# Move the expert down-projection weight loads from the sync engine's queue to the GpSimd queue

A Trainium2 kernel in raw Bass, reviewed for correctness before it was run.

## The reference

~~~python
import math
import jax, jax.numpy as jnp
from jax import lax
import numpy as np
D_MODEL = 1024
BATCH = 1
SEQ = 256
DEPTH = 1
N_META = 16
D_SSM = D_MODEL // 2
SSM_GROUP = 16
N_SSM_GROUPS = D_SSM // SSM_GROUP
SSM_STATE = 64
D_CONV = D_MODEL // 2
CONV_WIDTH = 31
N_EXPERTS = 32
TOP_K = 4
D_EXPERT = D_MODEL
SWIGLU_LIMIT = 7.0
SWIGLU_ALPHA = 1.702
RMS_EPS = 1e-6
LN_EPS = 1e-5
DT_MIN = 1e-3
DT_MAX = 1e-1
D_IN_PROJ = D_SSM + 2 * D_CONV + 2 * D_MODEL
kernel_name = "hybrid_s5_conformer_moe_block"
def _rmsnorm(x, g):
    xf = x.astype(jnp.float32)
    y = xf * lax.rsqrt(jnp.mean(xf * xf, axis=-1, keepdims=True) + RMS_EPS)
    return (y * g.astype(jnp.float32)).astype(x.dtype)
def _layernorm(x, g, b):
    xf = x.astype(jnp.float32)
    mu = jnp.mean(xf, axis=-1, keepdims=True)
    var = jnp.mean(jnp.square(xf - mu), axis=-1, keepdims=True)
    y = (xf - mu) * lax.rsqrt(var + LN_EPS)
    return (y * g.astype(jnp.float32) + b.astype(jnp.float32)).astype(x.dtype)
def _ssm_combine(left, right):
    ar_i, ai_i, br_i, bi_i = left
    ar_j, ai_j, br_j, bi_j = right
    return (ar_j * ar_i - ai_j * ai_i,
            ar_j * ai_i + ai_j * ar_i,
            ar_j * br_i - ai_j * bi_i + br_j,
            ar_j * bi_i + ai_j * br_i + bi_j)
def _s5_branch(u, a_re, a_im, log_dt, b_re, b_im, c_re, c_im, d_skip):
    bsz, seq_len, _ = u.shape
    uf = u.astype(jnp.float32).reshape(bsz, seq_len, N_SSM_GROUPS, SSM_GROUP)
    a_re = a_re.astype(jnp.float32)
    a_im = a_im.astype(jnp.float32)
    dt = jnp.exp(log_dt.astype(jnp.float32))[:, None]
    decay = jnp.exp(a_re * dt)
    abar_re = decay * jnp.cos(a_im * dt)
    abar_im = decay * jnp.sin(a_im * dt)
    den = a_re * a_re + a_im * a_im
    nr = abar_re - 1.0
    coef_re = (nr * a_re + abar_im * a_im) / den
    coef_im = (abar_im * a_re - nr * a_im) / den
    bu_re = jnp.einsum('blgh,gph->lbgp', uf, b_re.astype(jnp.float32))
    bu_im = jnp.einsum('blgh,gph->lbgp', uf, b_im.astype(jnp.float32))
    drive_re = coef_re * bu_re - coef_im * bu_im
    drive_im = coef_re * bu_im + coef_im * bu_re
    ar = jnp.broadcast_to(abar_re, (seq_len, 1, N_SSM_GROUPS, SSM_STATE))
    ai = jnp.broadcast_to(abar_im, (seq_len, 1, N_SSM_GROUPS, SSM_STATE))
    _, _, s_re, s_im = lax.associative_scan(_ssm_combine, (ar, ai, drive_re, drive_im), axis=0)
    y = (jnp.einsum('lbgp,ghp->blgh', s_re, c_re.astype(jnp.float32))
         - jnp.einsum('lbgp,ghp->blgh', s_im, c_im.astype(jnp.float32)))
    y = y.reshape(bsz, seq_len, D_SSM) + d_skip.astype(jnp.float32) * u.astype(jnp.float32)
    return y.astype(u.dtype)
def _conformer_branch(conv_in, dw_w, dw_b, ln_g, ln_b, w_conv_out):
    val, gate = jnp.split(conv_in, 2, axis=-1)
    c = val * jax.nn.sigmoid(gate)
    c = lax.conv_general_dilated(
        c, dw_w.astype(c.dtype), window_strides=(1,), padding=[(CONV_WIDTH - 1, 0)],
        dimension_numbers=('NWC', 'WIO', 'NWC'), feature_group_count=D_CONV) + dw_b.astype(c.dtype)
    c = _layernorm(c, ln_g, ln_b)
    c = jax.nn.silu(c)
    return c @ w_conv_out
def _hybrid_mixer(h, w_in, a_re, a_im, log_dt, b_re, b_im, c_re, c_im, d_skip,
                  w_s5_lin, w_s5_gate, dw_w, dw_b, ln_g, ln_b, w_conv_out, w_out):
    z = h @ w_in
    s1 = D_SSM
    s2 = s1 + 2 * D_CONV
    s3 = s2 + D_MODEL
    u_s5, conv_in, gate_a, gate_b = z[..., :s1], z[..., s1:s2], z[..., s2:s3], z[..., s3:]
    ya = jax.nn.gelu(_s5_branch(u_s5, a_re, a_im, log_dt, b_re, b_im, c_re, c_im, d_skip), approximate=False)
    ya = (ya @ w_s5_lin) * jax.nn.sigmoid(ya @ w_s5_gate)
    yb = _conformer_branch(conv_in, dw_w, dw_b, ln_g, ln_b, w_conv_out)
    merged = jax.nn.sigmoid(gate_a) * ya + jax.nn.sigmoid(gate_b) * yb
    return merged @ w_out
def _moe(h, router_w, router_b, w_gate_up, b_gate_up, w_down, b_down):
    bsz, seq_len, d = h.shape
    hf = h.reshape(bsz * seq_len, d)
    logits = (hf @ router_w + router_b).astype(jnp.float32)
    top_val, top_idx = lax.top_k(logits, TOP_K)
    probs = jax.nn.softmax(top_val, axis=-1)
    combine = jnp.sum(jax.nn.one_hot(top_idx, N_EXPERTS, dtype=jnp.float32) * probs[..., None], axis=1)
    combine = combine.astype(h.dtype)
    out = jnp.zeros_like(hf)
    for e in range(N_EXPERTS):
        gu = hf @ w_gate_up[e] + b_gate_up[e]
        g, lin = gu[:, :D_EXPERT], gu[:, D_EXPERT:]
        g = jnp.minimum(g, SWIGLU_LIMIT)
        lin = jnp.clip(lin, -SWIGLU_LIMIT, SWIGLU_LIMIT)
        act = g * jax.nn.sigmoid(SWIGLU_ALPHA * g) * (lin + 1.0)
        out = out + combine[:, e:e + 1] * (act @ w_down[e] + b_down[e])
    return out.reshape(bsz, seq_len, d)
def setup_inputs(seed: int = 0) -> dict:
    key = jax.random.key(seed)
    ks = jax.random.split(key, 32)
    f32 = jnp.float32
    nrm = lambda k, shape, scale: scale * jax.random.normal(k, shape, f32)
    G, P, H = N_SSM_GROUPS, SSM_STATE, SSM_GROUP
    a_im = jnp.broadcast_to(math.pi * jnp.arange(P, dtype=f32), (DEPTH, G, P))
    return {
        "x": jax.random.normal(ks[0], (BATCH, SEQ, D_MODEL), f32),
        "meta_tokens": nrm(ks[1], (N_META, D_MODEL), 1.0),
        "norm_mix_g": 1.0 + nrm(ks[2], (DEPTH, D_MODEL), 0.02),
        "w_in": nrm(ks[3], (DEPTH, D_MODEL, D_IN_PROJ), D_MODEL ** -0.5),
        "ssm_a_re": -0.5 + nrm(ks[4], (DEPTH, G, P), 0.01),
        "ssm_a_im": a_im + nrm(ks[5], (DEPTH, G, P), 0.01),
        "ssm_log_dt": jax.random.uniform(ks[6], (DEPTH, G), f32, math.log(DT_MIN), math.log(DT_MAX)),
        "ssm_b_re": nrm(ks[7], (DEPTH, G, P, H), (2.0 * H) ** -0.5),
        "ssm_b_im": nrm(ks[8], (DEPTH, G, P, H), (2.0 * H) ** -0.5),
        "ssm_c_re": nrm(ks[9], (DEPTH, G, H, P), (2.0 * P) ** -0.5),
        "ssm_c_im": nrm(ks[10], (DEPTH, G, H, P), (2.0 * P) ** -0.5),
        "ssm_d": nrm(ks[11], (DEPTH, D_SSM), 1.0),
        "w_s5_lin": nrm(ks[12], (DEPTH, D_SSM, D_MODEL), D_SSM ** -0.5),
        "w_s5_gate": nrm(ks[13], (DEPTH, D_SSM, D_MODEL), D_SSM ** -0.5),
        "conv_dw_w": nrm(ks[14], (DEPTH, CONV_WIDTH, 1, D_CONV), CONV_WIDTH ** -0.5),
        "conv_dw_b": nrm(ks[15], (DEPTH, D_CONV), 0.02),
        "conv_ln_g": 1.0 + nrm(ks[16], (DEPTH, D_CONV), 0.02),
        "conv_ln_b": nrm(ks[17], (DEPTH, D_CONV), 0.02),
        "w_conv_out": nrm(ks[18], (DEPTH, D_CONV, D_MODEL), D_CONV ** -0.5),
        "w_out": nrm(ks[19], (DEPTH, D_MODEL, D_MODEL), D_MODEL ** -0.5),
        "norm_ffn_g": 1.0 + nrm(ks[20], (DEPTH, D_MODEL), 0.02),
        "router_w": nrm(ks[21], (DEPTH, D_MODEL, N_EXPERTS), D_MODEL ** -0.5),
        "router_b": nrm(ks[22], (DEPTH, N_EXPERTS), 0.01),
        "w_gate_up": nrm(ks[23], (DEPTH, N_EXPERTS, D_MODEL, 2 * D_EXPERT), D_MODEL ** -0.5),
        "b_gate_up": nrm(ks[24], (DEPTH, N_EXPERTS, 2 * D_EXPERT), 0.02),
        "w_down": nrm(ks[25], (DEPTH, N_EXPERTS, D_EXPERT, D_MODEL), D_EXPERT ** -0.5),
        "b_down": nrm(ks[26], (DEPTH, N_EXPERTS, D_MODEL), 0.02),
        "norm_final_g": 1.0 + nrm(ks[27], (D_MODEL,), 0.02),
    }
def reference(x, meta_tokens, norm_mix_g, w_in, ssm_a_re, ssm_a_im, ssm_log_dt, ssm_b_re, ssm_b_im,
              ssm_c_re, ssm_c_im, ssm_d, w_s5_lin, w_s5_gate, conv_dw_w, conv_dw_b, conv_ln_g, conv_ln_b,
              w_conv_out, w_out, norm_ffn_g, router_w, router_b, w_gate_up, b_gate_up, w_down, b_down,
              norm_final_g):
    bsz = x.shape[0]
    meta = jnp.broadcast_to(meta_tokens[None].astype(x.dtype), (bsz, N_META, D_MODEL))
    h = jnp.concatenate([meta, x], axis=1)
    for i in range(DEPTH):
        h = h + _hybrid_mixer(_rmsnorm(h, norm_mix_g[i]), w_in[i], ssm_a_re[i], ssm_a_im[i], ssm_log_dt[i],
                              ssm_b_re[i], ssm_b_im[i], ssm_c_re[i], ssm_c_im[i], ssm_d[i],
                              w_s5_lin[i], w_s5_gate[i], conv_dw_w[i], conv_dw_b[i], conv_ln_g[i], conv_ln_b[i],
                              w_conv_out[i], w_out[i])
        h = h + _moe(_rmsnorm(h, norm_ffn_g[i]), router_w[i], router_b[i], w_gate_up[i], b_gate_up[i],
                     w_down[i], b_down[i])
    return _rmsnorm(h, norm_final_g)[:, N_META:]
_drawn_inputs = setup_inputs
def setup_inputs(seed=0):
    import zlib
    import numpy as np
    out = dict(_drawn_inputs(seed))
    spreads = {}
    factors = {'ssm_a_re': 200.0,
     'conv_ln_g': 2.796,
     'conv_ln_b': 2.812,
     'b_gate_up': 5.378,
     'b_down': 6.191,
     'norm_final_g': 30.673,
     'ssm_a_im': 64.0,
     'ssm_log_dt': 34.8,
     'ssm_b_re': 47.648,
     'ssm_b_im': 48.56,
     'ssm_c_re': 52.68,
     'ssm_c_im': 64.0,
     'router_b': 3.254}
    for name, (base, spread) in spreads.items():
        noise = np.random.default_rng([zlib.crc32(name.encode()), seed]).standard_normal(out[name].shape)
        drawn = base * np.exp(spread * noise) if base else spread * noise
        out[name] = __import__('jax').numpy.asarray(drawn.astype(out[name].dtype))
    for name, factor in factors.items():
        out[name] = (out[name] * factor).astype(out[name].dtype)
    return out
~~~

## The kernel before

This version passed the check below.

Parts that the change does not touch are left out, as marked.

~~~python
from contextlib import ExitStack
import numpy as np
import concourse.bass as bass
from concourse import mybir
F32 = mybir.dt.float32
BF16 = mybir.dt.bfloat16
I32 = mybir.dt.int32
ALU = mybir.AluOpType
ACT = mybir.ActivationFunctionType
AX_X = mybir.AxisListType.X
P = 128
D = 1024
KT = D // P
S = 256
ST = S // P
META = 16
L = S + META
DS = D // 2
MT = DS // P
NB = 16
QB = NB // MT
TAPS = 31
HALO = TAPS - 1 - META
EXP = 32
TOPK = 4
BS = 64
NBLK = EXP + (S * TOPK) // BS - 1
NBC = NBLK + 1
AHEAD = 3
TURNS = 5
EPS_RMS, EPS_LN = 1e-6, 1e-5
LIMIT, ALPHA = 7.0, 1.702
SLOT = 2048
NSLOT = 12
MSLOT = 8
SH = 4
TG = (TAPS + SH - 1) // SH
CW = HALO + L + 2
XW = S + SH * (TG - 1)
MAGIC = 1.5 * 2.0 ** 23
TWO_PI = (6.28125, 0.0019350051879882812, 3.0199159819567e-07)
LN2 = (0.693359375, -2.12194440e-4)
BIG = 9999.0
def build(nc, T, out):
    with ExitStack() as ctx:
        def sb(name, shape, dt=F32):
            return ctx.enter_context(nc.sbuf_tensor(name, shape, dt))
        def sem(name):
            return ctx.enter_context(nc.semaphore(name))
        Y_AT = NSLOT * SLOT
        G_AT = Y_AT + MT * S
        B_AT = G_AT + QB * L
        A_AT = B_AT + KT * L
# ... lines 54 to 189 left out
        blk_until = sb("blk_until", [1, EXP], I32)
        blk_last = sb("blk_last", [1, EXP], I32)
        decay, abr, abi, den, cre, cim = (sp_[:, n, :] for n in range(6))
        ps = ctx.enter_context(nc.psum_tensor("ps", [P, 8, 512], F32))
# ... lines 194 to 197 left out
        gu_in = [gu_even, [sem(f"gu_odd{n}") for n in range(AHEAD)] + gu_even[AHEAD:]]
        dn_in = [[sem(f"dn_{name}{n}") for n in range(KT)] for name in ("even", "odd")]
        pool_step, consts, tables, late_consts = sem("pool_step"), sem("consts"), sem("tables"), sem("late_consts")
        dve_step, act_step = sem("dve_step"), sem("act_step")
# ... lines 202 to 213 left out
        merge_ready, h2_ready, hf_ready = sem("merge_ready"), sem("h2_ready"), sem("hf_ready")
        h2T_act, h2T_dve, part1, rest1, part2, parts = (sem("h2T_act"), sem("h2T_dve"), sem("part1"), sem("rest1"),
                                                        sem("part2"), sem("parts"))
        logit_mm, top1, exps, masks, count_mm, pos_ready = (sem("logit_mm"), sem("top1"), sem("exps"), sem("masks"),
                                                            sem("count_mm"), sem("pos_ready"))
        plan_tr, plan_cols, plan_mm, plan_sel, plan = (sem("plan_tr"), sem("plan_cols"), sem("plan_mm"),
                                                       sem("plan_sel"), sem("plan"))
        onehot_ready, gather_mm, xT_ready = sem("onehot_ready"), sem("gather_mm"), sem("xT_ready")
        gu_done, dn_done, g1_ready, sg_ready, act_ready = (sem("gu_done"), sem("dn_done"), sem("g1_ready"),
                                                           sem("sg_ready"), sem("act_ready"))
        wsel_ready, act_tr, sel_tr, actT_ready, selT_ready = (sem("wsel_ready"), sem("act_tr"), sem("sel_tr"),
# ... lines 225 to 227 left out
        stored, bq_zero, bgu_in, rw_in, bias_parts = (sem("stored"), sem("bq_zero"), sem("bgu_in"), sem("rw_in"),
                                                      sem("bias_parts"))
        result, gated, rw_ready, h2_tr, wo_mm, final_sum = (sem("result"), sem("gated"), sem("rw_ready"),
                                                            sem("h2_tr"), sem("wo_mm"), sem("final_sum"))
        taps_ready, conv_mm, conv_sb, tap_in, shifts, cw_ready = (sem("taps_ready"), sem("conv_mm"), sem("conv_sb"),
                                                                  sem("tap_in"), sem("shifts"), sem("cw_ready"))
        scales = sem("scales")
# ... lines 235 to 238 left out
        s5g = T["w_s5_gate"][0].rearrange("(k p) n -> p k n", p=P)
        wco = T["w_conv_out"][0].rearrange("(k p) n -> p k n", p=P)
        wout = T["w_out"][0].rearrange("(k p) n -> p k n", p=P)
        in_cols = [0, 256, 512, 1024, 768, 1280] + [DS + 2 * DS + 256 * n for n in range(8)]
        loads = [w_in[:, :, c:c + 256] for c in in_cols]
        loads += [s5l[:, :, 0:512], s5g[:, :, 0:512], s5l[:, :, 512:1024], s5g[:, :, 512:1024]]
        loads += [wco[:, :, 0:512], wco[:, :, 512:1024]]
        loads += [wout[:, 2 * n:2 * n + 2, :] for n in range(4)]
        N_IN, N_LOADS = len(in_cols), len(loads)
        PE_ORDER = []
        between = {9: [("drives", 0)], 12: [("drives", 1)], 15: [("conv", 0), ("outputs", 0)], 16: [("drives", 2)],
                   18: [("conv", 1), ("outputs", 1)], 20: [("drives", 3)], 22: [("conv", 2), ("outputs", 2)],
                   24: [("outputs", 3), ("conv", 3)], 25: [("mean", 0)], 26: [("gelu", 0)]}
        for z in range(8, 2 * N_IN):
            PE_ORDER += between.get(z, []) + [("z", z)]
        def slot(n, dims):
            return view(ring, (n % MSLOT) * SLOT, *dims)
        USES = ["act"] * (2 * N_IN) + ["dve"] * (2 * KT)
        S5_USE, CO_USE = 2 * N_IN, 2 * N_IN + KT
        def emptied(eng, use):
            who = USES[use]
            eng.wait_ge(mm_act if who == "act" else mm_dve, USES[:use + 1].count(who))
        def used_up(eng, n):
            if n < N_IN:
                eng.wait_ge(mm, 2 * n + 2)
            elif n < N_IN + 4:
                eng.wait_ge(mm, S5_USE + 4 * ((n - N_IN) // 2 + 1))
            elif n < N_IN + 6:
                eng.wait_ge(mm, CO_USE + 4 * (n - N_IN - 3))
            elif n < N_LOADS - 1:
                eng.wait_ge(wo_used, n - N_IN - 5)
            else:
                eng.wait_ge(wo_mm, 2 * ST)
        gsl = [[[view(ring, k * SLOT + a * 1024, 2, 512) for a in range(2)] for k in range(KT)] for odd in range(2)]
        gwhole = [view(ring, k * SLOT, 4, 512) for k in range(KT)]
        spare = [(rC, 3072), (rF, 0), (rU, 0), (rQ, 0), (rT, 0), (rP, P)]
        for k in range(AHEAD):
            gsl[1][k] = [view(*spare[2 * k + a], 2, 512) for a in range(2)]
        DN_AT, DN_ODD = KT * SLOT, KT * 1024
        dsl = [[view(ring, DN_AT + odd * DN_ODD + k * 1024, 2, 512) for k in range(KT)] for odd in range(2)]
        block = ctx.enter_context(nc.Block())
        @block.sync
        def _(sp):
            sp.dma_start(xin[0:P, 0, :], T["x"][0, 0:P, :]).then_inc(x_in[0], 16)
            sp.dma_start(xin[0:P, 1, :], T["x"][0, P:S, :]).then_inc(x_in[1], 16)
            def load(n):
                if n >= MSLOT:
                    used_up(sp, n - MSLOT)
                dims = (KT, 256) if n < N_IN else ((MT, 512) if n < N_LOADS - 4 else (2, 1024))
                sp.dma_start(slot(n, dims), loads[n]).then_inc(slot_in[n % MSLOT], 16)
            def first_gu(e, k):
                rows = T["w_gate_up"][0, e, k * P:(k + 1) * P, :]
                if k < AHEAD:
                    for a in range(2):
                        sp.dma_start(gsl[e][k][a], rows[:, a * D:(a + 1) * D].rearrange("p (a b) -> p a b", b=512)
                                     ).then_inc(gu_in[e][k], 16)
                else:
                    sp.dma_start(gwhole[k], rows.rearrange("p (a b) -> p a b", b=512)).then_inc(gu_in[e][k], 16)
            def first_dn(e, k):
                sp.dma_start(dsl[e][k], T["w_down"][0, e, k * P:(k + 1) * P, :].rearrange("p (a b) -> p a b", b=512)
                             ).then_inc(dn_in[e][k], 16)
            sp.dma_start(xin[0:META, 2, :], T["meta_tokens"]).then_inc(x_in[2], 16)
            sp.dma_start(ldt, T["ssm_log_dt"].rearrange("o (b g) -> (o b) g", g=2)).then_inc(par_in, 16)
            sp.dma_start(arow[:, 2, :], T["ssm_a_re"].rearrange("o (b g) p -> (o b) (g p)", g=2)).then_inc(par_in, 16)
            sp.dma_start(arow[:, 3, :], T["ssm_a_im"].rearrange("o (b g) p -> (o b) (g p)", g=2)).then_inc(par_in, 16)
            for name, at, n in (("norm_mix_g", 0, 8), ("ssm_d", 8, 4), ("conv_dw_b", 12, 4), ("conv_ln_g", 16, 4),
                                ("conv_ln_b", 20, 4), ("norm_ffn_g", 24, 8)):
                sp.dma_start(rows1[at:at + n, :], T[name].rearrange("o (m p) -> (o m) p", p=P)).then_inc(rows_in, 16)
            for n, (b, c) in enumerate((("ssm_b_re", "ssm_c_re"), ("ssm_b_im", "ssm_c_im"))):
                sp.dma_start(bn[:, n, :, :], T[b][0].rearrange("g p h -> (g p) h").rearrange("(b q) h -> q b h", q=P)
                             ).then_inc(bc_in, 16)
                sp.dma_start(cn[:, n, :, :], T[c][0].rearrange("g h p -> (g h) p").rearrange("(m q) p -> q m p", q=P)
                             ).then_inc(bc_in, 16)
            for n in range(4):
                load(n)
            dw = T["conv_dw_w"][0].rearrange("j o (q c) -> (j o) q c", c=32)
            for a in range(TG):
                h = min(SH, TAPS - SH * a)
                sp.dma_start(rows2[16 * a:16 * a + 16, 0:32 * h].rearrange("q (h c) -> q h c", c=32),
                             dw[SH * a:SH * a + h].rearrange("h q c -> q h c")).then_inc(tap_in, 16)
            sp.dma_start(rows2[16 * (TG - 1):16 * TG, 96:128], dw[TAPS - 1]).then_inc(tap_in, 16)
            for n in range(4, N_IN):
                load(n)
            sp.wait_ge(glu, 1)
            for g in range(MT):
                for h in range(SH):
                    sp.dma_start(shifted[32 * h:32 * h + 32, :, g, :], cin[32 * g:32 * g + 32, :, h:h + XW]
                                 ).then_inc(shifts, 16)
            for n in range(N_IN, N_IN + 6):
                load(n)
            sp.wait_ge(drive_mm, 8 * MT)
            sp.dma_start(h2[:, 0, :], T["x"][0, 0:P, :]).then_inc(xres_in, 16)
            sp.dma_start(h2[:, 1, :], T["x"][0, P:S, :]).then_inc(xres_in, 16)
            for n in range(N_IN + 6, N_IN + 8):
                load(n)
            sp.wait_ge(y_mm, MT)
            for c in range(3):
                sp.dma_start(bgu[32 * c:32 * c + 32, :], T["b_gate_up"][0]).then_inc(bgu_in, 16)
            sp.wait_ge(y_pre, MT)
            sp.dma_start(rw, T["router_w"][0].rearrange("(k p) e -> p k e", p=P)).then_inc(rw_in, 16)
            sp.dma_start(rb, T["router_b"][0:1, :].to_broadcast([P, EXP])).then_inc(rw_in, 16)
            sp.dma_start(gffn, T["norm_ffn_g"][0:1, :].to_broadcast([P, D])).then_inc(late_in, 16)
            sp.dma_start(gfin, T["norm_final_g"].rearrange("(a n) -> a n", a=1).to_broadcast([P, D])
                         ).then_inc(late_in, 16)
            sp.wait_ge(conv_mm, MT)
            for k in range(KT):
                first_dn(0, k)
            for n in range(N_IN + 8, N_LOADS):
                load(n)
            for k in range(KT):
                used_up(sp, 2 * MSLOT + k)
                first_gu(0, k)
            sp.wait_ge(y_ready, 1)
            for h in range(2):
                sp.dma_start(ysb[64 * h:64 * h + EXP, :], T["b_down"][0, :, 512 * h:512 * h + 512]).then_inc(bdown_in, 16)
            sp.wait_ge(wo_mm, 2 * ST)
            for k in range(4):
                first_dn(1, k)
            sp.wait_ge(parts, ST)
            for k in range(4, KT):
                first_dn(1, k)
            sp.wait_ge(plan, 1)
            sp.wait_ge(plan_sel, 1)
            for k in range(AHEAD):
                first_gu(1, k)
            def used_by(e):
                return sp.value_load(blk_last[0:1, bass.ds(e, 1)], min_val=0, max_val=NBLK - 1)
            def load_gu(e, odd, first, until, last):
                for k in range(first, until):
                    sp.wait_ge(gu_done, last * KT + (k + 1))
                    rows = T["w_gate_up"][0, bass.ds(e, 1), k * P:(k + 1) * P, :]
                    if k < AHEAD:
                        for a in range(2):
                            sp.dma_start(gsl[odd][k][a], rows[:, :, a * D:(a + 1) * D].rearrange(
                                "o p (a b) -> p (o a) b", b=512)).then_inc(gu_in[odd][k], 16)
                    else:
                        sp.dma_start(gwhole[k], rows.rearrange("o p (a b) -> p (o a) b", b=512)
                                     ).then_inc(gu_in[odd][k], 16)
            def load_dn(e, odd, last):
                for k in range(KT):
                    sp.wait_ge(dn_done, last * KT + (k + 1))
                    sp.dma_start(dsl[odd][k], T["w_down"][0, bass.ds(e, 1), k * P:(k + 1) * P, :].rearrange(
                        "o p (a b) -> p (o a) b", b=512)).then_inc(dn_in[odd][k], 16)
            with sp.Fori(0, EXP // 2 - 2) as j:
                for odd in range(2):
                    last = used_by(2 * j + odd)
                    load_gu(2 * j + odd + 1, 1 - odd, AHEAD, KT, last)
                    load_dn(2 * j + odd + 2, odd, last)
                    load_gu(2 * j + odd + 2, odd, 0, AHEAD, last)
            last = used_by(EXP - 4)
            load_gu(EXP - 3, 1, AHEAD, KT, last)
            load_dn(EXP - 2, 0, last)
            load_gu(EXP - 2, 0, 0, AHEAD, last)
            last = used_by(EXP - 3)
            load_gu(EXP - 2, 0, AHEAD, KT, last)
            load_gu(EXP - 1, 1, 0, AHEAD, last)
            load_gu(EXP - 1, 1, AHEAD, KT, used_by(EXP - 2))
            load_dn(EXP - 1, 1, last)
            for c in range(ST):
                sp.wait_ge(result, c + 1)
                sp.dma_start(out[0, c * P:(c + 1) * P, :], h2[:, c, :]).then_inc(stored, 16)
            sp.wait_ge(stored, 16 * ST)
        @block.gpsimd
        def _(pool):
            n = [0]
            def link(ins):
                n[0] += 1
                ins.then_inc(pool_step, 1)
                pool.wait_ge(pool_step, n[0])
            link(nc.gpsimd.memset(ident[:, :], 0.0))
            nc.gpsimd.affine_select(out=ident[:, :], in_=ident[:, :], compare_op=ALU.not_equal, fill=1.0, base=0,
                                    pattern=[[-1, P]], channel_multiplier=1).then_inc(consts, 1)
            nc.gpsimd.memset(ones[:, :], 1.0).then_inc(consts, 1)
            nc.gpsimd.memset(invc[:, :], 1.0 / DS).then_inc(consts, 1)
            nc.gpsimd.iota(pidx[:, :], pattern=[[0, 1]], base=0, channel_multiplier=1,
                           allow_small_or_imprecise_dtypes=True).then_inc(consts, 1)
            nc.gpsimd.iota(expo[:, :], pattern=[[1, 17]], base=0, channel_multiplier=0,
                           allow_small_or_imprecise_dtypes=True).then_inc(consts, 1)
            link(nc.gpsimd.memset(seg[:, :], 1.0))
            link(nc.gpsimd.affine_select(out=seg[:, :], in_=seg[:, :], compare_op=ALU.is_ge, fill=0.0, base=0,
                                         pattern=[[-16, 8]], channel_multiplier=1))
            nc.gpsimd.affine_select(out=seg[:, :], in_=seg[:, :], compare_op=ALU.is_ge, fill=0.0, base=15,
                                    pattern=[[16, 8]], channel_multiplier=-1).then_inc(consts, 1)
            nc.gpsimd.memset(cin[:, :, 0:HALO], 0.0)
            nc.gpsimd.memset(cin[:, :, HALO + L:CW], 0.0).then_inc(consts, 1)
            nc.gpsimd.memset(bq, 0.0).then_inc(bq_zero, 1)
            pool.wait_ge(etab, 1)
            def table(q):
                if q >= 2:
                    pool.wait_ge(tab_used, q - 1)
                ct, st = cosT[q % 2], sinT[q % 2]
                def e1(t):
                    return t[:, q * QB:(q + 1) * QB, 0:17].unsqueeze(3).to_broadcast([P, QB, 17, 16])
                def e2(t):
                    return t[:, q * QB:(q + 1) * QB, 17:33].unsqueeze(2).to_broadcast([P, QB, 17, 16])
                def grid(t):
                    return t.rearrange("p j (a b) -> p j a b", b=16)
                nc.gpsimd.tensor_tensor(grid(ct), e1(ec), e2(ec), ALU.mult)
                link(nc.gpsimd.tensor_tensor(grid(tabtmp), e1(es), e2(es), ALU.mult))
                link(nc.gpsimd.tensor_tensor(grid(ct), grid(ct), grid(tabtmp), ALU.subtract))
                nc.gpsimd.tensor_tensor(grid(st), e1(es), e2(ec), ALU.mult)
                link(nc.gpsimd.tensor_tensor(grid(tabtmp), e1(ec), e2(es), ALU.mult))
                link(nc.gpsimd.tensor_tensor(grid(st), grid(st), grid(tabtmp), ALU.add))
                nc.gpsimd.engine_nop().then_inc(tables, 1)
            def tap_matrices(m):
                nc.gpsimd.tensor_tensor(wtap, sel32[:, :].unsqueeze(1).unsqueeze(1).to_broadcast([P, TG, MT, 32]),
                                        cw[:, :, MT * m:MT * m + MT].unsqueeze(3).to_broadcast([P, TG, MT, 32]),
                                        ALU.mult).then_inc(taps_ready, 1)
            table(0)
            table(1)
            pool.wait_ge(cw_ready, 1)
            tap_matrices(0)
            pool.wait_ge(mm_act, 12)
            nc.gpsimd.tensor_tensor(cin[:, :, HALO:HALO + L], cin[:, :, HALO:HALO + L], cgate, ALU.mult
                                    ).then_inc(glu, 1)
            table(2)
            for m in (1, 2, 3):
                if m == 2:
                    table(3)
                pool.wait_ge(conv_mm, m)
                tap_matrices(m)
            pool.wait_ge(bgu_in, 16 * 3)
            link(nc.gpsimd.tensor_copy(bp, bgu))
            link(nc.gpsimd.tensor_tensor(bgu, bgu, bp, ALU.subtract))
            link(nc.gpsimd.tensor_copy(bg2, bgu))
            link(nc.gpsimd.tensor_tensor(bgu, bgu, bg2, ALU.subtract))
            link(nc.gpsimd.tensor_copy(bp[32:64, :], bg2[32:64, :]))
            link(nc.gpsimd.tensor_copy(bp[64:96, :], bgu[64:96, :]))
            nc.gpsimd.engine_nop().then_inc(bias_parts, 1)
            pool.wait_ge(shifts, 16 * MT * SH)
            link(nc.gpsimd.memset(upper, 1.0))
            nc.gpsimd.affine_select(out=upper, in_=upper, compare_op=ALU.is_gt, fill=0.0, base=0,
                                    pattern=[[1, P]], channel_multiplier=-1).then_inc(late_consts, 1)
            nc.gpsimd.memset(onesb, 1.0).then_inc(late_consts, 1)
            nc.gpsimd.iota(slots, pattern=[[0, 2], [1, BS]], base=0, channel_multiplier=0,
                           allow_small_or_imprecise_dtypes=True).then_inc(late_consts, 1)
            nc.gpsimd.iota(blks, pattern=[[1, NBC]], base=0, channel_multiplier=0,
                           allow_small_or_imprecise_dtypes=True).then_inc(late_consts, 1)
            link(nc.gpsimd.memset(tri, 1.0))
            nc.gpsimd.affine_select(out=tri, in_=tri, compare_op=ALU.is_ge, fill=0.0, base=0,
                                    pattern=[[1, EXP]], channel_multiplier=-1).then_inc(late_consts, 1)
            pool.wait_ge(ln_ready, 1)
            nc.gpsimd.memset(ebias, 0.0).then_inc(late_consts, 1)
            nc.gpsimd.memset(selT, 0.0).then_inc(late_consts, 1)
            nc.gpsimd.memset(ysb, 0.0).then_inc(y_ready, 1)
            for c in range(ST):
                pool.wait_ge(part1, c + 1)
                nc.gpsimd.tensor_tensor(hr[:, c, :], hf[:, c, :], hp[:, 0, c, :], ALU.subtract).then_inc(rest1, 1)
                pool.wait_ge(part2, c + 1)
                nc.gpsimd.tensor_tensor(hp[:, 2, c, :], hr[:, c, :], hp[:, 1, c, :], ALU.subtract).then_inc(parts, 1)
            for c in range(ST):
                pool.wait_ge(final_sum, c + 1)
                nc.gpsimd.tensor_tensor(hr[:, c, :], h2[:, c, :], gfin, ALU.mult).then_inc(times_g, 1)
        @block.scalar
        def _(act):
            n = [0]
            def link(ins):
                n[0] += 1
                ins.then_inc(act_step, 1)
                act.wait_ge(act_step, n[0])
            act.wait_ge(dve_step, 1)
            link(nc.scalar.activation(ss[:, 15:16], ss[:, 14:15], ACT.Sqrt))
            for c in range(3):
                rows = P if c < 2 else META
                act.wait_ge(x_in[c], 16)
                ins = nc.scalar.activation(junk[0:rows, :], xin[0:rows, c, :], ACT.Square, accum_out=ss[0:rows, c:c + 1])
                if c < 2:
                    link(ins)
            ins.then_inc(sumsq, 1)
            act.wait_ge(ms_ready, 1)
            nc.scalar.activation(ss[:, 9:12], ss[:, 6:9], ACT.Sqrt).then_inc(root, 1)
            act.wait_ge(scales, 1)
            nc.scalar.activation(xin[:, 1, :], xin[:, 1, :], ACT.Copy, scale=ss[:, 13:14]).then_inc(normed, 1)
            act.wait_ge(par_cols, 1)
            for k in range(1, KT, 2):
                act.wait_ge(h_tr, k + 1)
                nc.scalar.activation(hT[:, k, :], ps[:, k % 4, 0:L], ACT.Copy, scale=colp[:, k:k + 1]).then_inc(h_act, 1)
            def empty_z(z):
                act.wait_ge(mm, z + 1)
                b = z % 4
                if z < 4:
                    ins = nc.scalar.copy(uT[:, z, :], ps[:, b, 0:L])
                elif z < 12:
                    m = 2 * ((z - 4) // 4) + z % 2
                    if (z - 4) % 4 < 2:
                        ins = nc.scalar.copy(cin[:, m, HALO:HALO + L], ps[:, b, 0:L])
                    else:
                        ins = nc.scalar.activation(cgate[:, m, :], ps[:, b, 0:L], ACT.Sigmoid)
                else:
                    ins = nc.scalar.activation(gates[:, z - 12, :], ps[:, b, 0:S], ACT.Sigmoid)
                ins.then_inc(mm_act, 1)
            def empty_drive(q):
                if q == 0:
                    act.wait_ge(bc_tr, 16)
                if q:
                    act.wait_ge(drive_used, q)
                for n in range(8):
                    act.wait_ge(drive_mm, 8 * q + n + 1)
                    nc.scalar.copy(drive[:, n % 2, n // 2, :], ps[:, 4 + n % 2, 0:L]).then_inc(drive_sb, 1)
            def gelu(q):
                act.wait_ge(y_pre, q + 1)
                nc.scalar.activation(ya[:, q, :], ya[:, q, :], ACT.Gelu).then_inc(ya_ready, 1)
            for z in range(4):
                empty_z(z)
            act.wait_ge(phases, 1)
            nc.scalar.activation(es[:, :, :], phase, ACT.Sin).then_inc(sines, 1)
            nc.scalar.activation(ec[:, :, :], phase, ACT.Sin, scale=0.5).then_inc(sines, 1)
            for z in range(4, 7):
                empty_z(z)
# ... lines 548 to 551 left out
            for step, m in PE_ORDER:
# ... lines 553 to 556 left out
                elif step == "conv":
                    act.wait_ge(conv_mm, m + 1)
                    if m == 0:
                        act.wait_ge(glu, 1)
# ... lines 561 to 602 left out
            nc.scalar.copy(xT, ps[:, 3, :].rearrange("p (k s) -> p k s", s=BS)).then_inc(xT_ready, 1)
            act.wait_ge(plan, 1)
            total = act.value_load(blk_until[0:1, EXP - 1:EXP], min_val=EXP, max_val=NBLK)
            def one_block(i):
                act.wait_ge(g1_ready, i + 1)
# ... lines 608 to 611 left out
                nc.scalar.copy(xT, ps[:, 3, :].rearrange("p (k s) -> p k s", s=BS)).then_inc(xT_ready, 1)
                act.wait_ge(dn_done, i * KT + KT)
                nc.scalar.copy(ysb, ps[:, 2, :]).then_inc(y_ready, 1)
            with act.Fori(0, EXP) as i:
                one_block(i)
            with act.Fori(0, (NBLK - EXP) // TURNS) as turn:
                with act.If(EXP + turn * TURNS < total):
                    with act.Fori(0, TURNS) as t:
                        with act.If(EXP + turn * TURNS + t < total):
                            one_block(EXP + turn * TURNS + t)
            for c in range(ST):
# ... lines 623 to 627 left out
        def _(dve):
# ... lines 629 to 716 left out
            TT = nc.vector.tensor_tensor
# ... lines 718 to 834 left out
            def second_norm(c):
                for h in range(2):
                    dve.wait_ge(wo_mm, 2 * c + h + 1)
                    part = h2[:, c, 512 * h:512 * h + 512]
                    TT(part, part, ps[:, 4 + 2 * c + h, :], ALU.add).then_inc(h2_ready, 1)
# ... lines 840 to 879 left out
            def ebias_for(i):
                for h in range(2):
                    ins = nc.vector.tensor_copy(ebias[:, h, BS * h:BS * h + BS],
                                                bk[:, bass.ds(i, 1)].to_broadcast([P, BS]))
                return ins
            def onehot_for():
# ... lines 886 to 904 left out
            nc.vector.tensor_copy(blk_until[:, :], ps[0:1, 2, 64:64 + EXP])
            nc.vector.tensor_scalar(blk_last[:, :], ps[0:1, 2, 64:64 + EXP], -1.0, None, ALU.add)
            dve.wait_ge(plan_mm, 1)
            link(nc.vector.tensor_copy(blk_expert[:, :], ps[0:1, 1, 128:128 + NBC]))
            link(nc.vector.tensor_scalar(blk_odd[:, :], blk_expert[:, :], 1, None, ALU.bitwise_and))
            nc.vector.engine_nop().then_inc(plan, 1)
            link(nc.vector.tensor_scalar(bk, ps[:, 1, 128:128 + NBC], pmod[:, :], None, ALU.is_equal))
            link(TT(off, blks, ps[:, 1, 192:192 + NBC], ALU.subtract))
# ... lines 913 to 924 left out
            nc.vector.engine_nop().then_inc(blk_step, 1)
            total = dve.value_load(blk_until[0:1, EXP - 1:EXP], min_val=EXP, max_val=NBLK)
            def one_block(i):
                dve.wait_ge(onehot_ready, i + 1)
# ... lines 929 to 932 left out
                dve.wait_ge(wsel_ready, i + 1)
                nc.vector.tensor_copy(cur, blkcol[:, :, bass.ds(i + 1, 1)].rearrange("p a b -> p (a b)")
                                      ).then_inc(blk_step, 1)
                dve.wait_ge(blk_step, i + 2)
# ... lines 937 to 951 left out
                nc.vector.tensor_copy(selT[64:128, 1, :], ps[64:128, 1, 0:S]).then_inc(selT_ready, 1)
            with dve.Fori(0, EXP) as i:
                one_block(i)
            with dve.Fori(0, (NBLK - EXP) // TURNS) as turn:
                with dve.If(EXP + turn * TURNS < total):
                    with dve.Fori(0, TURNS) as t:
                        with dve.If(EXP + turn * TURNS + t < total):
                            one_block(EXP + turn * TURNS + t)
            for c in range(ST):
# ... lines 961 to 975 left out
        def _(pe):
# ... lines 977 to 1022 left out
            def conv(m):
# ... lines 1024 to 1028 left out
                for a in range(TG):
                    for g in range(MT):
                        ins = nc.tensor.matmul(ps[32 * g:32 * g + 32, 7, (m % 2) * S:(m % 2) * S + S],
                                               wtap[:, a, g, :], shifted[:, m, g, SH * a:SH * a + S],
                                               start=(a == 0), stop=(a == TG - 1), tile_position=(0, 32 * g))
                ins.then_inc(conv_mm, 1)
            def mean():
                pe.wait_ge(conv_sb, MT)
# ... lines 1037 to 1119 left out
            for c in range(ST):
                for k in range(KT):
# ... lines 1122 to 1127 left out
                    for h in range(2):
                        ins = nc.tensor.matmul(ps[:, 4 + 2 * c + h, :], merged[:, k, c * P:(c + 1) * P],
                                               w[:, k % 2, 512 * h:512 * h + 512], start=(k == 0), stop=(k == KT - 1))
                        if k == KT - 1:
                            ins.then_inc(wo_mm, 1)
                    if c == 1:
                        if k % 2 and k < KT - 1:
# ... lines 1135 to 1159 left out
            def gather():
# ... lines 1161 to 1166 left out
                return ins
            def scatter(last=False):
                for c in range(ST):
                    for h in range(2):
                        ins = nc.tensor.matmul(ps[:, 4 + 2 * c + h, :], selT[:, h, c * P:(c + 1) * P], ysb,
                                               start=False, stop=False, skip_group_check=True)
                        if last:
                            ins.then_inc(scattered, 1)
            pe.wait_ge(pos_ready, 1)
# ... lines 1176 to 1178 left out
            ins.then_inc(pc_tr, 1)
            pe.wait_ge(parts, 2)
            pe.wait_ge(onehot_ready, 1)
            gather().then_inc(gather_mm, 1)
# ... lines 1183 to 1186 left out
            pe.wait_ge(bdown_in, 32)
            pe.wait_ge(plan, 1)
            total = pe.value_load(blk_until[0:1, EXP - 1:EXP], min_val=EXP, max_val=NBLK)
            def gate_up(e, odd, first, until):
                for k in range(first, until):
                    if k < AHEAD:
                        pe.wait_ge(gu_in[odd][k], e * 16 + 32 - 16 * odd)
                    else:
                        pe.wait_ge(gu_in[0][k], e * 16 + 16)
                    for a in range(2):
                        for h in range(2):
                            ins = nc.tensor.matmul(ps[64 * h:64 * h + 64, a, :], xT[:, k, :], gsl[odd][k][a][:, h, :],
                                                   start=False, stop=(k == KT - 1), skip_group_check=True,
                                                   tile_position=(0, 64 * h))
                    ins.then_inc(gu_done, 1)
            def down(e, odd):
                for k in range(KT):
                    pe.wait_ge(dn_in[odd][k], e * 8 + 16 - 8 * odd)
                    for h in range(2):
                        ins = nc.tensor.matmul(ps[64 * h:64 * h + 64, 2, :],
                                               actT[:, k % 4, 64 * (k // 4):64 * (k // 4) + 64],
                                               dsl[odd][k][:, h, :], start=(k == 0), stop=(k == KT - 1),
                                               skip_group_check=True, tile_position=(0, 64 * h))
                    ins.then_inc(dn_done, 1)
            def one_block(i):
                e = pe.value_load(blk_expert[0:1, bass.ds(i, 1)], min_val=0, max_val=EXP)
                odd = pe.value_load(blk_odd[0:1, bass.ds(i, 1)], min_val=0, max_val=1)
                pe.wait_ge(selT_ready, i + 1)
                for a in range(2):
# ... lines 1216 to 1218 left out
                pe.wait_ge(xT_ready, i + 1)
                with pe.If(odd < 1):
                    gate_up(e, 0, 0, AHEAD)
                with pe.If(odd > 0):
                    gate_up(e, 1, 0, AHEAD)
                gate_up(e, 0, AHEAD, KT)
# ... lines 1225 to 1236 left out
                pe.wait_ge(actT_ready, i + 1)
                with pe.If(odd < 1):
                    down(e, 0)
                with pe.If(odd > 0):
                    down(e, 1)
            with pe.Fori(0, EXP) as i:
                one_block(i)
            with pe.Fori(0, (NBLK - EXP) // TURNS) as turn:
                with pe.If(EXP + turn * TURNS < total):
                    with pe.Fori(0, TURNS) as t:
                        with pe.If(EXP + turn * TURNS + t < total):
                            one_block(EXP + turn * TURNS + t)
            pe.wait_ge(y_ready, total + 1)
            pe.wait_ge(selT_ready, total + 1)
            scatter(last=True)
_INS = ["x", "meta_tokens", "norm_mix_g", "w_in", "ssm_a_re", "ssm_a_im", "ssm_log_dt", "ssm_b_re", "ssm_b_im",
        "ssm_c_re", "ssm_c_im", "ssm_d", "w_s5_lin", "w_s5_gate", "conv_dw_w", "conv_dw_b", "conv_ln_g", "conv_ln_b",
        "w_conv_out", "w_out", "norm_ffn_g", "router_w", "router_b", "w_gate_up", "b_gate_up", "w_down", "b_down",
        "norm_final_g"]
def kernel(**inputs):
    import concourse.bacc as bacc
    from concourse.bass_utils import run_bass_kernel_spmd as run
    nc = bacc.Bacc("TRN2", target_bir_lowering=False, num_devices=1)
    arrays, aps = {}, {}
    for name in _INS:
        a = np.ascontiguousarray(inputs[name])
        arrays[f"in_{name}"] = a
        aps[name] = nc.dram_tensor(f"in_{name}", a.shape, mybir.dt.from_np(a.dtype), kind="ExternalInput").ap()
    out = nc.dram_tensor("out", (1, S, D), F32, kind="ExternalOutput").ap()
# ... lines 1266 to 1269 left out
~~~

## The change

The `w_down` tiles are now prefetched and streamed by GpSimd, which is idle during the expert loop, so the sync engine only streams `w_gate_up`. The two weight streams therefore no longer hold each other up while waiting on `gu_done` and `dn_done`. GpSimd starts the expert 0 tiles after the last convolution and the expert 1 tiles once the bf16 parts of the normalised activations are made. It then runs one loop over the remaining experts, using `blk_last` to find when each buffer is free.

~~~diff
--- before.py
+++ after.py
@@ -293,11 +293,8 @@
                         sp.dma_start(gsl[e][k][a], rows[:, a * D:(a + 1) * D].rearrange("p (a b) -> p a b", b=512)
                                      ).then_inc(gu_in[e][k], 16)
                 else:
                     sp.dma_start(gwhole[k], rows.rearrange("p (a b) -> p a b", b=512)).then_inc(gu_in[e][k], 16)
-            def first_dn(e, k):
-                sp.dma_start(dsl[e][k], T["w_down"][0, e, k * P:(k + 1) * P, :].rearrange("p (a b) -> p a b", b=512)
-                             ).then_inc(dn_in[e][k], 16)
             sp.dma_start(xin[0:META, 2, :], T["meta_tokens"]).then_inc(x_in[2], 16)
             sp.dma_start(ldt, T["ssm_log_dt"].rearrange("o (b g) -> (o b) g", g=2)).then_inc(par_in, 16)
             sp.dma_start(arow[:, 2, :], T["ssm_a_re"].rearrange("o (b g) p -> (o b) (g p)", g=2)).then_inc(par_in, 16)
             sp.dma_start(arow[:, 3, :], T["ssm_a_im"].rearrange("o (b g) p -> (o b) (g p)", g=2)).then_inc(par_in, 16)
@@ -339,25 +336,16 @@
             sp.dma_start(rb, T["router_b"][0:1, :].to_broadcast([P, EXP])).then_inc(rw_in, 16)
             sp.dma_start(gffn, T["norm_ffn_g"][0:1, :].to_broadcast([P, D])).then_inc(late_in, 16)
             sp.dma_start(gfin, T["norm_final_g"].rearrange("(a n) -> a n", a=1).to_broadcast([P, D])
                          ).then_inc(late_in, 16)
-            sp.wait_ge(conv_mm, MT)
-            for k in range(KT):
-                first_dn(0, k)
             for n in range(N_IN + 8, N_LOADS):
                 load(n)
             for k in range(KT):
                 used_up(sp, 2 * MSLOT + k)
                 first_gu(0, k)
             sp.wait_ge(y_ready, 1)
             for h in range(2):
                 sp.dma_start(ysb[64 * h:64 * h + EXP, :], T["b_down"][0, :, 512 * h:512 * h + 512]).then_inc(bdown_in, 16)
-            sp.wait_ge(wo_mm, 2 * ST)
-            for k in range(4):
-                first_dn(1, k)
-            sp.wait_ge(parts, ST)
-            for k in range(4, KT):
-                first_dn(1, k)
             sp.wait_ge(plan, 1)
             sp.wait_ge(plan_sel, 1)
             for k in range(AHEAD):
                 first_gu(1, k)
@@ -373,28 +361,20 @@
                                 "o p (a b) -> p (o a) b", b=512)).then_inc(gu_in[odd][k], 16)
                     else:
                         sp.dma_start(gwhole[k], rows.rearrange("o p (a b) -> p (o a) b", b=512)
                                      ).then_inc(gu_in[odd][k], 16)
-            def load_dn(e, odd, last):
-                for k in range(KT):
-                    sp.wait_ge(dn_done, last * KT + (k + 1))
-                    sp.dma_start(dsl[odd][k], T["w_down"][0, bass.ds(e, 1), k * P:(k + 1) * P, :].rearrange(
-                        "o p (a b) -> p (o a) b", b=512)).then_inc(dn_in[odd][k], 16)
             with sp.Fori(0, EXP // 2 - 2) as j:
                 for odd in range(2):
                     last = used_by(2 * j + odd)
                     load_gu(2 * j + odd + 1, 1 - odd, AHEAD, KT, last)
-                    load_dn(2 * j + odd + 2, odd, last)
                     load_gu(2 * j + odd + 2, odd, 0, AHEAD, last)
             last = used_by(EXP - 4)
             load_gu(EXP - 3, 1, AHEAD, KT, last)
-            load_dn(EXP - 2, 0, last)
             load_gu(EXP - 2, 0, 0, AHEAD, last)
             last = used_by(EXP - 3)
             load_gu(EXP - 2, 0, AHEAD, KT, last)
             load_gu(EXP - 1, 1, 0, AHEAD, last)
             load_gu(EXP - 1, 1, AHEAD, KT, used_by(EXP - 2))
-            load_dn(EXP - 1, 1, last)
             for c in range(ST):
                 sp.wait_ge(result, c + 1)
                 sp.dma_start(out[0, c * P:(c + 1) * P, :], h2[:, c, :]).then_inc(stored, 16)
             sp.wait_ge(stored, 16 * ST)
@@ -464,8 +444,14 @@
             link(nc.gpsimd.tensor_tensor(bgu, bgu, bg2, ALU.subtract))
             link(nc.gpsimd.tensor_copy(bp[32:64, :], bg2[32:64, :]))
             link(nc.gpsimd.tensor_copy(bp[64:96, :], bgu[64:96, :]))
             nc.gpsimd.engine_nop().then_inc(bias_parts, 1)
+            def first_dn(e, k):
+                pool.dma_start(dsl[e][k], T["w_down"][0, e, k * P:(k + 1) * P, :].rearrange("p (a b) -> p a b", b=512)
+                               ).then_inc(dn_in[e][k], 16)
+            pool.wait_ge(conv_mm, MT)
+            for k in range(KT):
+                first_dn(0, k)
             pool.wait_ge(shifts, 16 * MT * SH)
             link(nc.gpsimd.memset(upper, 1.0))
             nc.gpsimd.affine_select(out=upper, in_=upper, compare_op=ALU.is_gt, fill=0.0, base=0,
                                     pattern=[[1, P]], channel_multiplier=-1).then_inc(late_consts, 1)
@@ -485,8 +471,21 @@
                 pool.wait_ge(part1, c + 1)
                 nc.gpsimd.tensor_tensor(hr[:, c, :], hf[:, c, :], hp[:, 0, c, :], ALU.subtract).then_inc(rest1, 1)
                 pool.wait_ge(part2, c + 1)
                 nc.gpsimd.tensor_tensor(hp[:, 2, c, :], hr[:, c, :], hp[:, 1, c, :], ALU.subtract).then_inc(parts, 1)
+            pool.wait_ge(wo_mm, 2 * ST)
+            for k in range(KT):
+                first_dn(1, k)
+            pool.wait_ge(plan, 1)
+            def load_dn(e, odd, last):
+                for k in range(KT):
+                    pool.wait_ge(dn_done, last * KT + (k + 1))
+                    pool.dma_start(dsl[odd][k], T["w_down"][0, bass.ds(e, 1), k * P:(k + 1) * P, :].rearrange(
+                        "o p (a b) -> p (o a) b", b=512)).then_inc(dn_in[odd][k], 16)
+            with pool.Fori(0, EXP // 2 - 1) as j:
+                for odd in range(2):
+                    load_dn(2 * j + odd + 2, odd, pool.value_load(blk_last[0:1, bass.ds(2 * j + odd, 1)], min_val=0,
+                                                                  max_val=NBLK - 1))
             for c in range(ST):
                 pool.wait_ge(final_sum, c + 1)
                 nc.gpsimd.tensor_tensor(hr[:, c, :], h2[:, c, :], gfin, ALU.mult).then_inc(times_g, 1)
         @block.scalar
~~~

## The check

The check is the build for the chip, then a run in the instruction-level simulator with its race detector on. The run must end, and the outputs must be finite and agree with the reference within bounds. The ways it can end:

A. it passes
B. a data race: two accesses to the same memory (SBUF, PSUM or DRAM) that nothing orders, a PSUM bank conflict among them
C. a semaphore race: a wait that different increments can meet, or an increment or clear that is not ordered with a wait and can change what the wait sees
D. deadlock or hang: instructions wait on each other for ever, whether the build finds the cycle, the simulator stops, or the run times out
E. NaN or inf turns up in an output or on the way
F. wrong values: finite, but they differ from the reference by more than the check allows
G. a read of memory that was never written or still holds another tile's data, or an access out of bounds
H. the build refuses the kernel: no space, an operand or instruction that the hardware rules do not allow, or a check of the builder such as low-precision accumulation
I. the chip stops the program with an error

## The review, before the run

**Loop coverage.** The old sync code loaded down tiles for experts 2 to 29 in `Fori(0, EXP // 2 - 2)` and handled 30 and 31 after it. The new `pool.Fori(0, EXP // 2 - 1)` has 15 trips. It loads `2 * j + odd + 2`, which is 2 to 31, gated by `blk_last[2 * j + odd]`, which is 0 to 29. Parity, slot and gate match the old calls.

**`dn_in` counts.** Each load adds 16. PE waits for `e * 8 + 16 - 8 * odd`: 16 for e=0 and e=1, 32 for e=2 and e=3, 256 for e=30 and e=31. All increments now come from GpSimd. A refill is issued only after `dn_done` shows the previous tile was consumed. Safe.

**`blk_last` read on GpSimd.** DVE writes it before linked operations and before `plan`. `pool.wait_ge(plan, 1)` precedes the `value_load`. Safe.

**Deadlock.** `conv_mm` reaching 4 needs `tap_matrices(3)`, already issued. `wo_mm` and `plan` need nothing later on GpSimd: `late_consts`, `ln_ready`, `y_ready` and `parts` come before the new waits. The closing `final_sum` work follows all loads. Safe.

**Build rules.** The transfers are plain, with no transpose and unchanged dtype, and move 4 KiB per partition. The GpSimd queue allows that. Register offsets and `Fori` on this engine are new here, a small risk.

**`first_dn(0, k)`.** It writes ring columns 16384 to 24575. GpSimd waits for `conv_mm`, and `bgu_in` carries the sync engine's earlier `drive_mm` and `y_mm` waits. Earlier GpSimd operations are closed by `link`. The old path also followed `y_pre`; the new path does not. This matters only if something DVE reads for `y_pre` lives there, and the layout is not shown.

**Sync engine.** It still reaches `wo_mm` 4 through `used_up(sp, 23)` but no longer waits for `parts`. `first_gu(1, k)` into `rC`, `rF`, `rU`, `rQ`, `rT` and `rP` now rests on `plan` and `plan_sel` alone. That is probably enough but cannot be fully closed. Dropping the `dn_done` waits is harmless, since each gate/up refill has its own `gu_done` wait.

**`first_dn(1, k)`: the least trusted place.** `dsl[1]` starts at 16384 + 8192 = 24576 and ends at 32768. `Y_AT` is 24576, `G_AT` 25600, `B_AT` 26688 and `A_AT` 28864. Tiles k=4 to 7 cover 28672 to 32767, so they reach into the area at `A_AT`.

The old code split the load at exactly that boundary. Tiles 0 to 3 followed `wo_mm`; tiles 4 to 7 followed `sp.wait_ge(parts, ST)`. So memory under tiles 4 to 7 was released by `parts`. The natural tenant is `hr`, possibly with `hf`. Each is 2048 columns, and the last reader of `hr` before the expert loads is the operation that increments `parts`. `hp` must survive for the gathers, so it cannot be the tenant.

The new code issues `nc.gpsimd.tensor_tensor(hp[:, 2, c, :], hr[:, c, :], ...)`, then `pool.wait_ge(wo_mm, 2 * ST)`, then all eight transfers. `wo_mm` was satisfied long before, so nothing on GpSimd waits for `parts` to reach 2 before the transfers.

The c=0 operation is covered: `part2` reaching 2 follows `rest1` reaching 2, which completes after it. The c=1 operation is not. Its read of `hr[:, 1, :]` is tied to the overwriting transfers only by program order on GpSimd.

Program order does not provide completion. The Trainium skill's GPSIMD reference says each core goes on to the next instruction when its own share is finished. This kernel also uses `link` between dependent operations on one engine, even between two ACT writes of `junk`. A transfer overwriting an operand still being read needs the same treatment. A `pool.wait_ge(parts, ST)` would close it.

Two things could save the version: `hr[:, 1, :]` lying outside those columns, or the detector ordering a GpSimd transfer after earlier GpSimd arithmetic. The old wait speaks against the first and the `link` habit against the second.

**Numerics.** Operands and order of sums are unchanged.

Chances: A 0.29, B 0.60, C 0.02, D 0.03, E 0.01, F 0.01, G 0.01, H 0.03, I 0.00.

Forecast: B

## The result

The version failed with a data race.

~~~text
RaceCondition: Single-core race (core 0)
WRITE(ring) without proper synchronization with prior op READ(ring) which is Pool instruction #79, but this WRITE is only synchronized with Pool instructions through #78. The current op is SDMA packets on SWDGE queue 0 (qPoolDynamic) engines 0,1,2,3,4,5,6,7,8,9,10,11,12,13,14,15 (#15 on engine 0).
Prior Instruction I-629 :  PL TensorTensor wait:S[part2]>=2 out=[dt.bfloat16@rC_set+5120:[[8192, 128], [1, 1024]]] in=[dt.float32@ring_set+31936:[[32960, 128], [1, 1024]], dt.bfloat16@rC_set+3072:[[8192, 128], [1, 1024]]] op=AluOpType.subtract  update:S[parts]++1
Current Instruction I-638 :  PL DMACopy out=[dt.float32@ring_set+31744:[[32960, 128], [1, 1024]]] in=[dt.float32@in_w_down_set+1966080:[[1024, 128], [1, 1024]]] queue=qPoolDynamic mode=Copy oob_is_err=True cce_op=AluOpType.bypass single_packet=False ant_dge_precooked=False  update:S[dn_odd7]+=16
~~~

## The repair

A later version passed the same check. Against the failing version:

~~~diff
--- before.py
+++ after.py
@@ -467,18 +467,19 @@
             nc.gpsimd.memset(ebias, 0.0).then_inc(late_consts, 1)
             nc.gpsimd.memset(selT, 0.0).then_inc(late_consts, 1)
             nc.gpsimd.memset(ysb, 0.0).then_inc(y_ready, 1)
             for c in range(ST):
                 pool.wait_ge(part1, c + 1)
                 nc.gpsimd.tensor_tensor(hr[:, c, :], hf[:, c, :], hp[:, 0, c, :], ALU.subtract).then_inc(rest1, 1)
                 pool.wait_ge(part2, c + 1)
                 nc.gpsimd.tensor_tensor(hp[:, 2, c, :], hr[:, c, :], hp[:, 1, c, :], ALU.subtract).then_inc(parts, 1)
             pool.wait_ge(wo_mm, 2 * ST)
+            pool.wait_ge(parts, ST)
             for k in range(KT):
                 first_dn(1, k)
             pool.wait_ge(plan, 1)
             def load_dn(e, odd, last):
                 for k in range(KT):
                     pool.wait_ge(dn_done, last * KT + (k + 1))
                     pool.dma_start(dsl[odd][k], T["w_down"][0, bass.ds(e, 1), k * P:(k + 1) * P, :].rearrange(
                         "o p (a b) -> p (o a) b", b=512)).then_inc(dn_in[odd][k], 16)
             with pool.Fori(0, EXP // 2 - 1) as j:
~~~

## Why

**The fault.** GpSimd's last arithmetic before the moved expert 1 loads is `nc.gpsimd.tensor_tensor(hp[:, 2, c, :], hr[:, c, :], hp[:, 1, c, :], ALU.subtract).then_inc(parts, 1)`. The new code follows it with `pool.wait_ge(wo_mm, 2 * ST)` and then `first_dn(1, k)` for all eight k. No wait on `parts` comes between them, and the expert 1 tiles lie partly over memory that this subtraction reads.

**The arithmetic.** `DN_AT` is 8 * 2048 = 16384 and `DN_ODD` is 8 * 1024 = 8192. `dsl[1][7]` therefore starts at 16384 + 8192 + 7168 = 31744, the write address in the message. The semaphore `dn_odd7` also names k=7. The write covers ring columns 31744 to 32767.

The prior instruction reads ring columns 31936 to 32959 in float32. Its output `rC_set+5120` fits `hp[:, 2, 1, :]`, because 2 * 2048 + 1024 = 5120. Its wait is `part2` >= 2, which is `c + 1` for c=1. The ring operand is thus `hr[:, 1, :]`. The overlap is columns 31936 to 32767, 832 float32 columns in every partition.

**Why the existing waits do not order the two.** `wo_mm` counts the finished groups of output-projection matmuls. `second_norm(c)` waits for `2 * c + h + 1` of them, so for c=1 it needs all four. By its name it feeds the normalised rows from which the parts are made, though the lines in between are left out. On that reading the count was reached before the subtraction started, and waiting for it afterwards proves nothing about the subtraction.

The message says the write is synchronised through Pool instruction #78 but not #79. This fits the wait on `part2`: reaching 2 implies that the c=1 `rest1` subtraction, the one just before, had finished. The lines that would show that link are left out. The only thing placing #79 before the transfer is program order on GpSimd. The checker does not count that as completion.

**What the old code did.** On the sync engine, tiles 0 to 3 followed `wo_mm` and tiles 4 to 7 followed `sp.wait_ge(parts, ST)`. The move to GpSimd kept the first wait and dropped the second.

**The repair.** The one added line is `pool.wait_ge(parts, ST)`. `parts` rises by one as each of the two subtractions completes. A value of 2 therefore means both reads of `hr` are over before any `first_dn(1, k)` is issued. This restores a true completion order and does not merely silence the check. Tiles 0 to 3 now wait for `parts` as well, which the old code did not require. `wo_mm` stays as the gate the old code used for tiles 0 to 3.

Nothing else changed between the failing and the passing version. The rest of the move therefore passes the check as written. That includes the `Fori` on GpSimd, the `dn_in` counts, the first loads without `y_pre`, and the sync engine's `first_gu(1, k)` without `parts`.

**Not settled.** The evidence does not show where `hf` lies, but tiles 4 to 6 end at column 31743, below the read of `hr[:, 1, :]` that starts at 31936, and the write is synchronised with everything through #78, so of tiles 4 to 7 only tile 7 needed `parts`. Placing the wait only before tile 4, as the old code did, would probably be enough (not run).

## On a chip

Whether the fault could do harm on a chip is not settled: the Trainium skill's GPSIMD reference says a core moves on when its own share is finished and nothing holds the next Pool instruction back for the others, but it says this of Pool instructions that read what another core wrote, not of a transfer that overwrites `hr[:, 1, :]` while it is being read. That a DMA issued this way can overtake the read is not stated on that page. Seven transfers are issued ahead of the colliding one, so whether it would land early enough in practice is not shown.

## The review in hindsight

The review forecast B and named the cause. The deciding step was to compute the extent of `dsl[1]` and notice that the old code split its load just where tiles 4 to 7 begin, so "memory under tiles 4 to 7 was released by `parts`". From there it took `hr` as the likely tenant and separated the two trips. It found c=0 covered through `part2` and `rest1`, and c=1 tied to the transfers by program order alone. The message agrees: synchronised through #78 and not #79, with the read of `hr[:, 1, :]`.

It also refused program order as completion, pointing to the `link` habit in the same kernel, and it proposed the wait that the repair adds. Its remaining doubts, `first_dn(0, k)` without `y_pre` and `first_gu(1, k)` without `parts`, are closed, as far as this check goes, by the repaired version's pass. No real flaw.

## What to carry to other kernels

When work moves from one engine's queue to another, list every wait that stood before it and carry each one over, unless the new engine's other waits already cover what it guards or the moved work does not touch it; this includes a wait on a semaphore that the new engine itself increments. A transfer issued by the engine whose arithmetic last read the buffer is not ordered after that read by program order; it needs a wait on the read's completion or an explicit drain. A wait in the old code that split a run of transfers may mark where another tenant's memory begins, so compute the addresses on both sides of it before dropping it.
